# A change to a kernel

A Trainium2 kernel in raw Bass. Each change is traced through the code before it is run; then its result is given, and at the end why.

## The inputs

From the reference program:

~~~python
D_MODEL = 1024
BATCH = 1
SEQ = 512
DEPTH = 2
D_PLE = 256
D_LRU = 3 * D_MODEL // 4
D_RET = 3 * D_MODEL // 4
D_SGU = D_MODEL // 2
D_MIX = D_LRU + D_RET + D_SGU
LRU_BLOCKS = 8
LRU_BLOCK_DIM = D_LRU // LRU_BLOCKS
CONV_WIDTH = 4
LRU_C = 8.0
RET_HEADS = 6
RET_HEAD_DIM = D_RET // RET_HEADS
RET_CHUNK = 128
ROPE_BASE = 10000.0
SGU_GROUPS = 4
SGU_GROUP_DIM = D_SGU // SGU_GROUPS
SGU_CHUNK = 128
D_IN = 2 * D_LRU + 4 * D_RET + 3 * D_SGU
EPS = 1e-6
_first_inputs = first_inputs
_narrow_inputs = first_inputs
DEPTH_2 = 1
GRID_W = 64
CTX_LEN = 256
HEAD_DIM = 128
N_Q_HEADS = 4
N_KV_HEADS = 2
Q_PER_KV = N_Q_HEADS // N_KV_HEADS
ATTN_WIDTH = N_Q_HEADS * HEAD_DIM
KV_WIDTH = N_KV_HEADS * HEAD_DIM
AXIS_DIM = HEAD_DIM // 2
ROPE_THETA = 10000.0
Q_BLOCK = 128
CONV_WIDTH_2 = D_MODEL - ATTN_WIDTH
CONV_K = 3
MIX_WIDTH = ATTN_WIDTH + CONV_WIDTH_2
Q_END = ATTN_WIDTH
K_END = Q_END + KV_WIDTH
KV_END = K_END + KV_WIDTH
CB_END = KV_END + CONV_WIDTH_2
N_EXPERTS = 32
def setup_inputs(seed=0):
    out = dict(first_inputs(seed))
    for name, value in second_inputs(seed + 1).items():
        if name != "x":
            out[name + "_2"] = value
    return out
def setup_inputs(seed=0):
    import zlib
    import numpy as np
    out = dict(_drawn_inputs(seed))
    spreads = {}
    factors = {'lru_b_a': 4.919,
     'lru_b_x': 2.79,
     'g_norm2_2': 3.917,
     'g_q_2': 2.812,
     'b_router_2': 4.48,
     'b_gate_up_2': 6.141,
     'b_down_2': 22.208}
    for name, (base, spread) in spreads.items():
        noise = np.random.default_rng([zlib.crc32(name.encode()), seed]).standard_normal(out[name].shape)
        drawn = base * np.exp(spread * noise) if base else spread * noise
        out[name] = __import__('jax').numpy.asarray(drawn.astype(out[name].dtype))
    for name, factor in factors.items():
        out[name] = (out[name] * factor).astype(out[name].dtype)
    return out
~~~

## The kernel

This version passes the check below. Parts that the changes do not touch are left out, as marked.

~~~python
from contextlib import ExitStack
import numpy as np
# ... lines 3 to 8 stand in the diff
ACT = mybir.ActivationFunctionType
AX = mybir.AxisListType
N_CONST = 9
EPSC = EPS = 1e-6
_LOW = int((2 * np.pi - 6.28125) * 2 ** 21) / 2 ** 21
TWO_PI = (6.28125, _LOW, 2 * np.pi - 6.28125 - _LOW)
P = 128
S = 512
D = 1024
DK = D // P
ST = S // P
L = 2
LRU_T = 768 // P
# ... lines 22 to 27 left out
KEYS = S + CTX
KT = KEYS // P
E_N, TOP = 32, 4
DFF = 1024
LIMIT, ALPHA = 7.0, 1.702
BLOCKS = 48
LIST_ROWS = (BLOCKS + 1) * P
# ... lines 35 to 40 stand in the diff
_n = 0
for _name, _w in (("mix_norm", DK), ("ple_norm", DK), ("conv_w", CONV * LRU_T), ("conv_b", LRU_T),
                  ("b_a", LRU_T), ("b_x", LRU_T), ("lam", LRU_T), ("ret_norm", HEADS),
                  ("decay_rate", LRU_T)):
    PC[_name] = _n
    _n += _w
NPAR = _n
QC = {}
# ... lines 49 to 55 stand in the diff
def q_(par2, name, i=0, n=1):
    return par2[:, QC[name] + i:QC[name] + i + n]
class Groups:
    def __init__(self, nc, ctx, name, banks, order):
        self.full = ctx.enter_context(nc.semaphore(f"{name}_full"))
        self.free = ctx.enter_context(nc.semaphore(f"{name}_free"))
        self.banks, self.order, self.n = banks, order, len(order)
        self.at = {g: i for i, g in enumerate(order)}
        assert len(self.at) == self.n
    def bank(self, g):
        return self.banks[self.at[g] % len(self.banks)]
    def done(self, layer, g):
        return layer * self.n + self.at[g] + 1
# ... lines 69 to 78 left out
PAIRS = lru_pairs()
def build(nc, io, stop=99):
    ctx = ExitStack()
    with ctx:
        def sb(name, shape, dt=F32):
# ... lines 84 to 93 stand in the diff
        cst = sb("cst", [P, E_N + 24])
        cst_i = sb("cst_i", [P, ST * TOP], I32)
        brt = sb("router_bias", [P, E_N])
        cond = sb("cond", [P, DK, 2])
        tri = sb("tri", [P, P])
        par_all = sb("par_all", [P, L, NPAR])
        par = sb("par", [P, NPAR])
        par2 = sb("par2", [P, NPAR2])
        mv = sb("mv", [P, ST, 2])
        bn = sb("bn", [P, ST, 6])
# ... lines 104 to 111 stand in the diff
            assert at[0] + n <= scr_size, at
            v = scr[:, at[0]:at[0] + n]
            at[0] += n
            if len(dims) == 2:
                v = v.rearrange("p (a b) -> p a b", a=dims[0])
            return v
        at = [0]
# ... lines 119 to 133 left out
        at = [0]
# ... lines 135 to 147 left out
        at = [0]
# ... lines 149 to 156 left out
        nblk, pend, pbase, zer, ended = (carve(at, E_N) for _ in range(5))
        gates = carve(at, ST, TOP)
        gsum = carve(at, ST)
        slotf = carve(at, ST * TOP)
# ... lines 161 to 181 stand in the diff
        be_dram = nc.dram_tensor("block_expert", [P, 1], I32, kind="Internal").ap()
        v_order, a_order = [], []
        a_order += ["norm1"] + [f"xl{i}" for i in range(6)]
        v_order += [f"gl{i}" for i in range(6)]
# ... lines 186 to 217 left out
        CV = Groups(nc, ctx, "cv", [0, 1, 2, 3, 4, 5], [f"w{i}" for i in range(DK)] + ["logits", "pos"])
        CA = Groups(nc, ctx, "ca", [6, 7], ["norm2"] + [f"t{i}" for i in range(8)])
# ... lines 220 to 223 left out
        w_in = [sem(f"unit_in{i}") for i in range(RING)]
# ... lines 225 to 229 left out
        pool_turns = sem("pool_turns")
# ... lines 231 to 243 left out
        var_ready = sem("var_ready")
        sgu_std = sem("sgu_std")
        vn2_ready = sem("gating_v_ready")
        mix_ready = sem("mix_ready")
# ... lines 248 to 254 stand in the diff
            (BA, f"vx{ST - 1}"), (BV, f"q{QH - 1}"), (BA, "cb3"), (BA, "cc3"), (BV, "cx3"),
            (CV, "w3"), (CV, "w7"), (CV, "logits")]
        f_ready, fm_ready = sem("x_ready"), sem("x_modulated")
        c_in, cm_ready, cmm_ready = sem("ctx_in"), sem("ctx_scaled"), sem("ctx_modulated")
# ... lines 259 to 271 left out
        list_init, list_out, acc_init = sem("list_init"), sem("list_out"), sem("acc_init")
        ATT_SCALE = float(P) ** -0.5
        SH1, SC1, GT1, SH2, SC2, GT2 = range(0, 48, 8)
        def tail_sp(sp):
            for t in range(RING, UNITS_TAIL):
# ... lines 277 to 282 stand in the diff
            sp.wait_ge(be_ready, 1)
# ... lines 284 to 289 stand in the diff
                pe.wait_ge(w_in[t % RING], 16 * ((L * UNITS_LAYER + t) // RING + 1))
                return ring[:, t % RING, :].rearrange("p (k n) -> p k n", k=DK)
            def slot(t):
                return ring[:, t % RING, :].rearrange("p (k n) -> p k n", k=DK)
# ... lines 294 to 299 left out
            def sums(pool, g, first, n, free_n=True, cols=S):
                pe.wait_ge(pool.free, pool.reusable(0, g))
                for k in range(n):
                    pe.wait_ge(sq2_ready, first + k + 1)
# ... lines 304 to 307 left out
            pe.wait_ge(V.free, L * V.n + len(V.banks))
            pe.wait_ge(A.free, L * A.n + len(A.banks))
# ... lines 310 to 356 left out
            def scores(n):
# ... lines 358 to 362 left out
                mm(ps[:, b + 1, 0:CTX], q, kTa[:, h // 2, S:KEYS], True, True).then_inc(sc_full, 1)
# ... lines 364 to 392 left out
            pe.wait_ge(CV.free, CV.reusable(0, g))
# ... lines 394 to 398 left out
            m.then_inc(CV.full, 1)
            for i in range(8):
                g, t = f"t{i}", i // 2
                pe.wait_ge(CA.free, CA.reusable(0, g))
# ... lines 403 to 405 left out
                m.then_inc(CA.full, 1)
            g = "pos"
            pe.wait_ge(chosen_ready, 1)
            pe.wait_ge(CV.free, CV.reusable(0, g))
# ... lines 410 to 413 left out
            m.then_inc(CV.full, 1)
            experts_pe(pe, mm)
        def tail_act(act, squares, root):
            sk = dict(rd=sq2_ready, fr=sq2_free)
            def copy(out, pool, g, cols=S):
                act.wait_ge(pool.full, pool.done(0, g))
                nc.scalar.activation(out, ps[:, pool.bank(g), 0:cols], ACT.Copy).then_inc(pool.free, 1)
# ... lines 421 to 464 left out
            for n in range(QH * ST):
# ... lines 466 to 469 left out
                s_ = ps[:, b:b + 2, :].rearrange("p a b -> p (a b)")[:, 0:KEYS]
                nc.scalar.activation(prob[:, n % 2, :], s_, ACT.Exp, bias=small[:, 16 + n % 2:17 + n % 2],
                                     scale=ATT_SCALE, accum_out=small[:, 18 + n % 2:19 + n % 2]).then_inc(exp_ready, 1)
# ... lines 473 to 477 left out
            for k in range(DK):
                shift(yT[:, k, :], k, SH2, 0, n2_scaled, k + 1, h2_ready)
            for i in range(8):
                t = i // 2
# ... lines 482 to 487 stand in the diff
        def turned_copy(act, n):
            act.wait_ge(pt_full, n + 1)
            t = n % ST
            src = ps[:, 4:6, :].rearrange("p a b -> p (a b)")[:, 0:KEYS].rearrange("p (j q) -> p j q", j=KT)
            nc.scalar.activation(eT[:, :, t * P:(t + 1) * P], src, ACT.Copy).then_inc(pt_ready, 1)
        def tail_dve(dve, inverse, rope):
            def full(pool, g, cols=S):
                dve.wait_ge(pool.full, pool.done(0, g))
                return ps[:, pool.bank(g), 0:cols]
            dve.sem_inc(BV.free, len(BV.banks))
            dve.sem_inc(BA.free, len(BA.banks))
            dve.sem_inc(std2_free, 2)
            def modulation(j):
                x = full(BV, f"ada{j}")[:, 0:8].rearrange("p (m c) -> p m c", m=4)
                b = q_(par2, "b_ada", 4 * j, 4).unsqueeze(2).to_broadcast([P, 4, 2])
                nc.vector.tensor_tensor(ada[:, 4 * j:4 * j + 4, :], x, b, ALU.add).then_inc(BV.free, 1)
# ... lines 504 to 528 left out
            def head(i, g, gain, out, cols, rotate):
                x = full(BV, g, cols)
                r = inverse(3 + i, std2_ready, 3 + i + 1, std2, cols=cols)
                dst = tmp2[:, 0, :] if rotate else out
                nc.vector.scalar_tensor_tensor(dst, x, q_(par2, gain), r, ALU.mult, ALU.mult)
                dve.drain().then_inc(BV.free, 1)
                dve.sem_inc(std2_free, 1)
# ... lines 536 to 549 left out
            for i in range(4):
# ... lines 551 to 561 left out
                nc.vector.tensor_tensor(mix[:, 12 + i, :], mix[:, 12 + i, :], t, ALU.mult).then_inc(conv_ready, 1)
            def rows_max(n):
                b = 2 * (n % 2)
                dve.wait_ge(sc_full, n + 1)
                s_ = ps[:, b:b + 2, :].rearrange("p a b -> p (a b)")[:, 0:KEYS]
# ... lines 567 to 571 left out
            for n in range(QH * ST):
# ... lines 573 to 582 left out
                if n % ST == ST - 1:
                    h = n // ST
                    dve.wait_ge(o_full, h + 1)
                    nc.vector.tensor_copy(mix[:, 8 + h, :], ps[:, 6, :]).then_inc(o_ready, 1)
            dve.sem_inc(CV.free, len(CV.banks))
            dve.sem_inc(CA.free, len(CA.banks))
            for m in range(DK):
                nc.vector.scalar_tensor_tensor(hT[:, m, :], full(CV, f"w{m}"), ada[:, GT1 + m, 0:1], hT[:, m, :],
                                               ALU.mult, ALU.add).then_inc(h3_ready, 1)
                dve.drain().then_inc(CV.free, 1)
# ... lines 593 to 599 left out
            dve.drain().then_inc(CV.free, 1)
# ... lines 601 to 634 left out
            dve.drain().then_inc(CV.free, 1)
# ... lines 636 to 638 left out
            nc.vector.tensor_scalar(ended, pend, q_(par2, "part"), None, ALU.is_le)
# ... lines 640 to 645 left out
            nc.vector.tensor_scalar(be_i[:], beI, float(E_N - 1), None, ALU.min).then_inc(be_ready, 1)
            nc.vector.tensor_copy(np_i[:], npI[0:1, :]).then_inc(np_ready, 1)
# ... lines 648 to 654 left out
            nc.vector.tensor_copy(ent_i[:, :, 0], cst_i[:])
            nc.vector.tensor_copy(ent_i[:, :, 1].bitcast(F32), gates.rearrange("p t k -> p (t k)"))
            dve.drain()
# ... lines 658 to 798 stand in the diff
                pool.wait_ge(lst_in, count)
                pool.sem_inc(pool_turns, 1)
# ... lines 801 to 823 stand in the diff
                sp.wait_ge(fin_ready, DK + k + 1)
                sp.dma_start(io["out"][k * P:(k + 1) * P, :], hT[:, k, :]).then_inc(out_done, 16)
            sp.wait_ge(out_done, 16 * DK)
        def final_pe(pe, mm):
# ... lines 828 to 839 left out
        def final_act(act):
            act.drain()
            for k in range(DK):
                act.wait_ge(fin_ready, k + 1)
                nc.scalar.activation(xg_flat[:, k * S:(k + 1) * S], hT[:, k, :], ACT.Square).then_inc(sq3_ready, 1)
            act.wait_ge(sq3_ready, DK + 1)
            nc.scalar.activation(glu, ps[:, 6, :], ACT.Sqrt, bias=EPSC, scale=1.0 / D).then_inc(std3_ready, 1)
        def final_dve(dve):
            dve.sem_inc(DV.free, len(DV.banks))
            for k in range(DK):
                dve.wait_ge(DV.full, DV.done(0, f"t{k}"))
                nc.vector.scalar_tensor_tensor(hT[:, k, :], ps[:, DV.bank(f"t{k}"), :], ada[:, GT2 + k, 0:1],
                                               hT[:, k, :], ALU.mult, ALU.add).then_inc(fin_ready, 1)
                dve.drain().then_inc(DV.free, 1)
            dve.wait_ge(std3_ready, 1)
            nc.vector.reciprocal(glu, glu)
            dve.drain()
# ... lines 857 to 863 stand in the diff
            for kt in range(DK):
                sp.dma_start(hT[:, kt, :], io["xT"][kt * P:(kt + 1) * P, :]).then_inc(x_in, 16)
            for s in range(RING):
                sp.dma_start(ring[:, s, :], io["units"][s]).then_inc(w_in[s], 16)
            with sp.Fori(0, L) as layer:
                for u, (pool, g) in enumerate(unit_last):
                    sp.wait_ge(pool.full, pool.done(layer, g))
                    n = layer * UNITS_LAYER + (u + RING)
                    sp.dma_start(ring[:, u % RING, :].unsqueeze(1),
                                 io["units"][bass.ds(n, 1)].rearrange("a p n -> p a n")).then_inc(w_in[u % RING], 16)
# ... lines 874 to 877 left out
        def _(pe):
            pe.wait_ge(const_in, 16 * N_CONST)
            def mm(out, lhsT, rhs, start, stop):
                return pe.matmul(out, lhsT, rhs, start=start, stop=stop)
            def norm_sums(pool, g, layer, first, n, ready, free, buf, cols=S, per=NSQ):
                pe.wait_ge(pool.free, pool.reusable(layer, g))
                for k in range(n):
                    pe.wait_ge(ready, layer * per + first + k + 1)
# ... lines 886 to 899 left out
            with pe.Fori(0, L) as layer:
# ... lines 901 to 919 left out
                for g in range(2):
                    pe.wait_ge(xc_ready, layer * 6 + 3 * g + 3)
                    for m in range(3):
                        ks = [(n, k) for n, (k, mm_) in enumerate(PAIRS) if mm_ == m]
# ... lines 924 to 1000 left out
        def _(act):
# ... lines 1002 to 1006 left out
            nc.scalar.activation(cond[:], q_(par2, "cond", 0, 2 * DK).rearrange("p (k c) -> p k c", k=DK), ACT.Tanh,
                                 scale=0.5).then_inc(prep_a, 1)
# ... lines 1009 to 1011 left out
            def squares(first, n, tile, ready, ready_at, buf, cols=S, free_at=0, rd=None, fr=None):
                for k in range(n):
# ... lines 1014 to 1016 left out
                    nc.scalar.activation(buf[:, (first + k) % 2, 0:cols], tile(k), ACT.Square).then_inc(rd or sq_ready, 1)
# ... lines 1018 to 1094 left out
        def _(dve):
# ... lines 1096 to 1133 left out
            posi, ang, turn, turni = tmp[:, 2, :], tmp[:, 3, :], xc[:, 0, :], xc[:, 1, :]
            nc.vector.tensor_copy(ang, posi.bitcast(I32))
            dve.drain()
            nc.vector.tensor_scalar(ang, ang, q_(par2, "inv_freq"), None, ALU.mult)
# ... lines 1138 to 1155 left out
            nc.vector.tensor_scalar(rsin, rsin, q_(par2, "rope_sign"), None, ALU.mult)
# ... lines 1157 to 1173 left out
            with dve.Fori(0, L) as layer:
# ... lines 1175 to 1205 left out
                for g in range(2):
# ... lines 1207 to 1220 left out
                    dve.wait_ge(A.full, A.done(layer, f"i{3 * g + 2}"))
# ... lines 1222 to 1293 left out
                for j in range(4):
                    x = full(V, f"mx{j}")
                    nc.vector.tensor_tensor(tmp[:, j, :].rearrange("p (c i) -> p c i", c=ST),
                                            x.rearrange("p (c i) -> p c i", c=ST),
                                            bsb[:, j, :].unsqueeze(1).to_broadcast([P, ST, P]),
                                            ALU.add).then_inc(V.free, 1)
# ... lines 1300 to 1303 left out
                for m in range(DK):
                    nc.vector.tensor_tensor(hT[:, m, :], full(V, f"w{m}"), hT[:, m, :], ALU.add).then_inc(h_ready, 1)
# ... lines 1306 to 1311 left out
                for m in range(DK):
# ... lines 1313 to 1317 left out
                    nc.vector.scalar_tensor_tensor(hT[:, m, :], t, 0.5, hT[:, m, :], ALU.mult,
                                                   ALU.add).then_inc(h_ready, 1)
# ... lines 1320 to 1322 left out
        def _(pool):
            for dst, name in ((ident[:], "ident"), (tri[:], "tri"), (before[:], "before"), (cst[:], "cst"),
                              (par_all[:], "par"), (par2[:], "par2"), (cst_i[:], "cst_i")):
                pool.dma_start(dst, io[name]).then_inc(const_in, 16)
            pool.dma_start(decay, io["decay"]).then_inc(const_in, 16)
            pool.dma_start(brt[:], io["b_router"].partition_broadcast(P)).then_inc(const_in, 16)
            pool.dma_start(tmp[:, 2, :].bitcast(I32), io["positions"].partition_broadcast(P)).then_inc(pos_in, 16)
            pool.dma_start(list_dram[:, :], io["list_init"]).then_inc(list_init, 16)
            for t in range(ACC_ROWS // P):
                pool.dma_start(acc_dram[t * P:(t + 1) * P, :], io["zeros"]).then_inc(acc_init, 16)
            for layer in range(L):
                if layer:
                    pool.wait_ge(mix_ready, layer)
                pool.dma_start(lngb[:, 0, :], io["ln_g"][layer].partition_broadcast(P)).then_inc(sgu_in, 16)
                pool.dma_start(lngb[:, 1, :], io["ln_b"][layer].partition_broadcast(P)).then_inc(sgu_in, 16)
                pool.dma_start(bsb, io["b_s"][layer].partition_broadcast(P)).then_inc(sgu_in, 16)
                pool.dma_start(wsT, io["wsT"][layer]).then_inc(sgu_in, 16)
            pool.wait_ge(h_ready, (2 * L + 1) * DK)
# ... lines 1341 to 1346 stand in the diff
            for j in range(ST * TOP):
                nc.gpsimd.indirect_dma_start(out=list_dram[:, :],
                                             out_offset=bass.IndirectOffsetOnAxis(ap=slot_u[:, j:j + 1], axis=0),
                                             in_=ent_i[:, j, :], in_offset=None).then_inc(list_out, 16)
            experts_pool(pool)
def constants():
# ... lines 1353 to 1359 left out
    half = np.arange(64, dtype=f)
    inv = (f(10000.0) ** (-half / f(64))).astype(f)
    inv2 = (f(10000.0) ** (-np.arange(0, 64, 2, dtype=f) / f(64))).astype(f)
    axis, i = p // 64, p % 32
# ... lines 1364 to 1367 left out
    return {
        "ident": np.eye(P, dtype=f), "tri": np.triu(np.ones((P, P), f)), "before": np.triu(np.ones((P, P), f), 1),
        "cst": np.tile(np.concatenate([np.arange(E_N), 2 * np.arange(24)]).astype(f), (P, 1)),
        "cst_i": (p[:, None] + P * (np.arange(ST * TOP) // TOP)[None, :]).astype(np.int32),
        "decay": (decay * P ** -0.5).astype(f),
# ... lines 1373 to 1379 stand in the diff
    return np.moveaxis(v.reshape(*v.shape[:-1], -1, P), -1, 0)
def unit(w, k):
    w = w.reshape(k, P, -1).transpose(1, 0, 2).reshape(P, -1)
    return np.pad(w, ((0, 0), (0, UNIT - w.shape[1])))
def layout(x):
# ... lines 1385 to 1427 left out
    w_moe = np.empty((E_N, 6, P, DK, 512), np.float32)
    for half in range(2):
        for part in range(2):
# ... lines 1431 to 1433 left out
    par = np.concatenate([tiles(X["mix_norm"]), tiles(X["ple_norm"]),
                          tiles(X["lru_conv_w"]).reshape(P, L, -1), tiles(X["lru_conv_b"]), tiles(X["lru_b_a"]),
                          tiles(X["lru_b_x"]), tiles(X["lru_lambda"]), tiles(X["ret_norm"]),
                          np.zeros((P, L, LRU_T), np.float32)], axis=2)
    cond = np.stack([tiles(X["c_2"][0]), tiles(X["c_ctx_2"])], axis=-1).reshape(P, -1)
# ... lines 1439 to 1445 stand in the diff
        "b_moe": np.concatenate([bg, X["b_down_2"][0]], axis=1), "par": par, "par2": par2,
        "b_router": X["b_router_2"][0], "positions": X["positions"][0],
        "ln_g": X["sgu_ln_g"], "ln_b": X["sgu_ln_b"], "b_s": X["sgu_b_s"],
        "wsT": X["sgu_w_s"].transpose(0, 3, 1, 2),
# ... lines 1450 to 1452 left out
def kernel(**inputs):
# ... lines 1454 to 1457 left out
    io = {k[3:]: nc.dram_tensor(k, v.shape, mybir.dt.from_np(v.dtype), kind="ExternalInput").ap()
          for k, v in arrays.items()}
    io["out"] = nc.dram_tensor("out_T", (D, S), F32, kind="ExternalOutput").ap()
# ... lines 1461 to 1463 left out
~~~

## The check

Each version is built for the chip and then run in the instruction-level simulator with its race detector on. The run must end, and the outputs must be finite and agree with the reference within bounds. A version can fail by a data race, a semaphore race, a deadlock, NaN or inf, wrong values, a read of memory that it has not written, or a refusal by the build. The simulator fills memory that was never written with NaN and refuses most reads of bytes that still belong to an earlier tile.

## Change 1, to the kernel above

~~~diff
--- before.py
+++ after.py
@@ -3,6 +3,7 @@
 import concourse.bass as bass
 from concourse import mybir
 F32 = mybir.dt.float32
+F32R = mybir.dt.float32r
 I32 = mybir.dt.int32
 U32 = mybir.dt.uint32
 ALU = mybir.AluOpType
@@ -35,6 +36,12 @@
 ACC_ROWS = S + P
 UNIT = 4096
 RING = 4
+HALF = UNIT // 2
+HALVES = 12
+RAW, SPLIT = 6, 4
+ORDER = [(j, q) for j in range(4) for q in range(2)] + [(4, 0), (5, 0), (4, 1), (5, 1)]
+POOL_LOW = (2, 6, 10)
+DVE_LOW = tuple(h for h in range(HALVES) if h not in POOL_LOW)
 UNITS_LAYER = 20
 UNITS_TAIL = 20
 PC = {}
@@ -49,7 +56,7 @@
 _n = 0
 for _name, _w in (("final_norm", DK), ("b_ada", 48), ("g_norm1", DK), ("g_norm2", DK), ("g_q", 1), ("g_k", 1),
                   ("w_conv", 12), ("g_final", DK), ("cond", 2 * DK), ("inv_freq", 1), ("rope_sign", 1),
-                  ("part", 1)):
+                  ("part", 1), ("part32", 1)):
     QC[_name] = _n
     _n += _w
 NPAR2 = _n
@@ -84,10 +91,7 @@
             return ctx.enter_context(nc.sbuf_tensor(name, shape, dt))
         def sem(name):
             return ctx.enter_context(nc.semaphore(name))
-        ring = sb("ring", [P, RING, UNIT])
-        mix = sb("mix", [P, 16, S])
         hT = sb("hT", [P, DK, S])
-        yT = sb("yT", [P, DK, S])
         ident = sb("ident", [P, P])
         ones = sb("ones", [P, P])
         before = sb("before", [P, P])
@@ -104,8 +108,34 @@
         small = sb("small", [P, 64])
         ada = sb("ada", [P, 48, 2])
         coef = sb("coef", [P, 3, DK])
+        lst = sb("lst", [P, 2, 2], I32)
+        np_i = sb("np_i", [1, 1], I32)
+        be_i = sb("be_i", [P, 1], I32)
+        be_r = sb("be_r", [1, P], I32)
+        slot_u = sb("slot_u", [P, ST * TOP], U32)
+        ent_i = sb("ent_i", [P, ST * TOP, 2], I32)
+        prep = sb("prep", [P, 7, L * LRU_T])
         scr_size = 17700
-        scr = sb("scr", [P, scr_size])
+        early = ExitStack()
+        mix = early.enter_context(nc.sbuf_tensor("mix", [P, 16, S], F32))
+        ring = early.enter_context(nc.sbuf_tensor("ring", [P, RING, UNIT], F32))
+        yT = early.enter_context(nc.sbuf_tensor("yT", [P, DK, S], F32))
+        scr = early.enter_context(nc.sbuf_tensor("scr", [P, scr_size], F32))
+        early.close()
+        raw = sb("raw", [P, RAW, HALF])
+        wsp = sb("w_split", [P, SPLIT, 2, HALF], F32R)
+        hTe = sb("hidden_T", [P, 2, D], F32R)
+        xgT = sb("rows_T", [P, 2, 2, D], F32R)
+        xgy = sb("rows", [P, 4, D])
+        h_sb = sb("hidden", [P, D])
+        act_buf = sb("act_buf", [P, 3, S])
+        b_split = sb("bias_split", [2 * E_N, 3 * D], F32R)
+        sel = sb("expert_rows", [2 * E_N, 2, P], F32R)
+        be_bc = sb("block_experts", [2 * E_N, P])
+        be_bi = sb("block_experts_int", [2 * E_N, P], I32)
+        xg, y_sb = xgy[:, 0:2, :], xgy[:, 2:4, :]
+        b_raw = xgy[0:2 * E_N, 0:3, :].rearrange("p a b -> p (a b)")
+        glu, thb, lin = (act_buf[:, i, :] for i in range(3))
         ps = ctx.enter_context(nc.psum_tensor("ps", [P, 8, 512], F32))
         def carve(at, *dims):
             n = int(np.prod(dims))
@@ -161,21 +191,7 @@
         beI, npI = carve(at, 1), carve(at, 1)
         hot2n = carve(at, 24)
         h2n = carve(at, ST, D)
-        assert at[0] <= scr_size
-        at = [0]
-        xg = carve(at, 2, D)
-        xgT = carve(at, 2, D)
-        h_sb = carve(at, D)
-        hTe = carve(at, D)
-        y_sb = carve(at, 2, D)
-        brow = carve(at, 2, 3 * D)
-        glu, thb, lin = carve(at, S), carve(at, S), carve(at, S)
-        lst = sb("lst", [P, 2, 2], I32)
-        np_i = sb("np_i", [1, 1], I32)
-        be_i = sb("be_i", [P, 1], I32)
-        be_r = sb("be_r", [1, P], I32)
-        slot_u = sb("slot_u", [P, ST * TOP], U32)
-        ent_i = sb("ent_i", [P, ST * TOP, 2], I32)
+        assert at[0] <= 6 * D
         h2_dram = nc.dram_tensor("h2_rows", [S, D], F32, kind="Internal").ap()
         acc_dram = nc.dram_tensor("acc_rows", [ACC_ROWS, D], F32, kind="Internal").ap()
         list_dram = nc.dram_tensor("slot_list", [LIST_ROWS, 2], I32, kind="Internal").ap()
@@ -248,7 +264,6 @@
         pg_ready = sem("ple_gate_ready")
         prep_v, prep_a = sem("prep_v"), sem("prep_a")
         NSQ, NSTD = 22, 8
-        prep = sb("prep", [P, 7, L * LRU_T])
         prep_t, prep_n, prep_w, prep_e, prep_l, prep_c, prep_r = (
             prep[:, i, :].rearrange("p (l t) -> p l t", l=L) for i in range(7))
         tail_last = [(BV, f"ada{j}") for j in range(12)] + [
@@ -277,6 +292,7 @@
                 pool, g = tail_last[t - RING]
                 sp.wait_ge(pool.full, pool.done(0, g))
                 sp.dma_start(ring[:, t % RING, :], io["units"][L * UNITS_LAYER + t]).then_inc(w_in[t % RING], 16)
+            bias_sp(sp)
             for t in range(ST):
                 sp.wait_ge(h2n_ready, t + 1)
                 sp.dma_start(h2_dram[t * P:(t + 1) * P, :], h2n[:, t, :]).then_inc(h2_out, 16)
@@ -284,6 +300,7 @@
             sp.dma_start(be_dram[:, :], be_i[:]).then_inc(be_out, 16)
             sp.wait_ge(be_out, 16)
             sp.dma_start(be_r[:], be_dram.rearrange("p a -> a p")).then_inc(be_in, 16)
+            sp.dma_start(be_bi[:], be_dram.rearrange("p a -> (p a)").partition_broadcast(2 * E_N)).then_inc(be_bc_in, 16)
             experts_sp(sp)
         def tail_pe(pe, mm):
             def need(t):
@@ -482,6 +499,7 @@
                 copy(h2n[:, t, (i % 2) * S:(i % 2 + 1) * S], CA, f"t{i}")
                 if i % 2:
                     act.drain().then_inc(h2n_ready, 1)
+            bias_act(act)
             act.wait_ge(gate_d, 1)
             nc.scalar.activation(gates, gates, ACT.Exp).then_inc(gate_exp, 1)
             experts_act(act)
@@ -658,141 +676,210 @@
             nc.vector.tensor_copy(slot_u[:], slotf)
             dve.drain().then_inc(ent_ready, 1)
             experts_dve(dve)
-        n_in = [sem(f"expert_unit{j}") for j in range(6)]
-        brow_in = [sem(f"bias_in{j}") for j in range(2)]
+        raw_in = [sem(f"half_in{j}") for j in range(RAW)]
+        bias_in, bias_high, bias_split, be_bc_in = (sem(n) for n in ("bias_in", "bias_high", "bias_split", "be_bc_in"))
         lst_in, xg_in = sem("slots_in"), sem("rows_in")
-        gu_full, dn_full, t_full, t_out = sem("gu_full"), sem("dn_full"), sem("t_full"), sem("t_out")
+        high = sem("high_ready")
+        low_v, low_p = sem("low_ready_v"), sem("low_ready_p")
+        used = sem("half_used")
+        t_full, t_high, t_out = sem("t_full"), sem("t_high"), sem("t_out")
+        sel_ready = sem("sel_ready")
         glu_ready, th2_ready, act_ready = sem("glu_ready"), sem("tanh_ready"), sem("act_ready")
         ye_ready, scattered, y_free = sem("ye_ready"), sem("scattered"), sem("y_free")
         acc_in, fin_ready, out_done, z_ready = sem("acc_in"), sem("fin_ready"), sem("out_done"), sem("z_ready")
         sq3_ready, std3_ready = sem("sq3_ready"), sem("std3_ready")
-        def eslot(j):
-            if j < RING:
-                return ring[:, j, :].rearrange("p (k n) -> p k n", k=DK)
-            return mix[:, 8 * (j - RING):8 * (j - RING + 1), :]
-        def eslot_flat(j):
-            return ring[:, j, :] if j < RING else mix[:, 8 * (j - RING):8 * (j - RING + 1), :].rearrange("p a b -> p (a b)")
         def block_pairs(eng):
             eng.wait_ge(np_ready, 1)
             return eng.value_load(np_i[0:1, 0:1], min_val=1, max_val=BLOCKS // 2)
+        def low_done(b, h):
+            s_, own = (low_p, POOL_LOW) if h in POOL_LOW else (low_v, DVE_LOW)
+            return s_, len(own) * (b + 1) + own.index(h) + 1
+        def raw_landed(b, h):
+            return raw_in[h % RAW], 16 * (2 * b + h // RAW + 1)
+        def bias_sp(sp):
+            sp.wait_ge(CV.full, CV.done(0, "w7"))
+            for i in range(2):
+                sp.dma_start(b_raw[i * E_N:(i + 1) * E_N, :], io["b_moe"]).then_inc(bias_in, 16)
+        def bias_act(act):
+            act.wait_ge(bias_in, 32)
+            nc.scalar.activation(b_split[:], b_raw, ACT.Copy).then_inc(bias_high, 1)
+        def bias_pool(pool):
+            pool.wait_ge(bias_high, 1)
+            nc.gpsimd.tensor_tensor(b_split[E_N:2 * E_N, :], b_raw[E_N:2 * E_N, :],
+                                    b_split[E_N:2 * E_N, :].bitcast(F32), ALU.subtract).then_inc(bias_split, 1)
+            nc.gpsimd.memset(xgy[:], 0.0)
+            pool.drain()
         def experts_sp(sp):
             sp.wait_ge(be_in, 16)
             n = block_pairs(sp)
             sp.wait_ge(CV.full, CV.n)
+            def load(b, hs):
+                e = sp.value_load(be_r[0:1, bass.ds(b, 1)], min_val=0, max_val=E_N - 1)
+                for h in hs:
+                    j, q = ORDER[h]
+                    before_, hb = (b - 1, h + RAW) if h < RAW else (b, h - RAW)
+                    sp.wait_ge(*low_done(before_, hb))
+                    sp.dma_start(raw[:, h % RAW, :].unsqueeze(1),
+                                 io["w_moe"][bass.ds(6 * e + j, 1), :, q * HALF:(q + 1) * HALF]
+                                 .rearrange("a p n -> p a n")).then_inc(raw_in[h % RAW], 16)
             with sp.Fori(0, n) as i:
                 for s in range(2):
-                    b = 2 * i + s
-                    e = sp.value_load(be_r[0:1, bass.ds(b, 1)], min_val=0, max_val=E_N - 1)
-                    sp.wait_ge(dn_full, 2 * b + 2)
-                    sp.dma_start(brow[0:1, s, :], io["b_moe"][bass.ds(e, 1), :]).then_inc(brow_in[s], 16)
-                    for j in range(6):
-                        if j < 4:
-                            sp.wait_ge(gu_full, 4 * b + j + 1)
-                        else:
-                            sp.wait_ge(dn_full, 2 * b + 4)
-                        sp.dma_start(eslot_flat(j).unsqueeze(1),
-                                     io["w_moe"][bass.ds(6 * e + j, 1)].rearrange("a p n -> p a n")).then_inc(n_in[j], 16)
-            final_sp(sp)
+                    load(2 * i + s, range(HALVES))
+            load(2 * n, range(SPLIT))
+            final_sp(sp, n)
         def experts_pe(pe, mm):
             n = block_pairs(pe)
             pe.wait_ge(CA.free, CA.n + len(CA.banks))
             pe.wait_ge(CV.free, CV.n + len(CV.banks))
-            pe.sem_inc(gu_full, 4)
-            pe.sem_inc(dn_full, 4)
             def turn(src, bank):
                 for j in range(4):
                     m = pe.transpose(ps[:, bank, j * P:(j + 1) * P], src[:, j * P:(j + 1) * P], ident[:])
                 m.then_inc(t_full, 1)
+            def half(b, s, h):
+                j, q = ORDER[h]
+                rows = xgT[:, s] if j < 4 else hTe[:]
+                w = wsp[:, h % SPLIT]
+                if q == 0:
+                    mm(ps[:, j, :], sel[:, s, :], b_split[:, j * S:(j + 1) * S], True, False)
+                pe.wait_ge(high, HALVES * b + h + 1)
+                for k in range(4):
+                    at_ = (4 * q + k) * P
+                    for part in range(2):
+                        mm(ps[:, j, :], rows[:, part, at_:at_ + P], w[:, 0, k * S:(k + 1) * S], False, False)
+                pe.wait_ge(*low_done(b, h))
+                for k in range(4):
+                    at_ = (4 * q + k) * P
+                    m = mm(ps[:, j, :], rows[:, 0, at_:at_ + P], w[:, 1, k * S:(k + 1) * S], False,
+                           q == 1 and k == 3)
+                m.then_inc(used, 1)
+            pe.wait_ge(bias_split, 1)
             pe.wait_ge(xg_in, 16)
             turn(xg[:, 0, 0:S], 6)
             turn(xg[:, 0, S:D], 7)
             with pe.Fori(0, n) as i:
                 for s in range(2):
                     b = 2 * i + s
+                    pe.wait_ge(sel_ready, b + 1)
+                    pe.wait_ge(t_out, 4 * b + 1)
+                    half(b, s, 0)
                     pe.wait_ge(t_out, 4 * b + 2)
-                    pe.wait_ge(brow_in[s], 16 * i + 16)
-                    def first(j):
-                        pe.wait_ge(n_in[j], 16 * b + 16)
-                        w = eslot(j)
-                        mm(ps[:, j, :], ones[0:1, :], brow[0:1, s, j * S:(j + 1) * S], True, False)
-                        for k in range(DK):
-                            m = mm(ps[:, j, :], xgT[:, s, k * P:(k + 1) * P], w[:, k, :], False, k == DK - 1)
-                        m.then_inc(gu_full, 1)
-                    def second(ks):
-                        for j in range(2):
-                            if ks[0] == 0:
-                                pe.wait_ge(n_in[4 + j], 16 * b + 16)
-                                mm(ps[:, 4 + j, :], ones[0:1, :], brow[0:1, s, (4 + j) * S:(5 + j) * S], True, False)
-                            w = eslot(4 + j)
-                            for k in ks:
-                                m = mm(ps[:, 4 + j, :], hTe[:, k * P:(k + 1) * P], w[:, k, :], False, k == DK - 1)
-                            if ks[-1] == DK - 1:
-                                m.then_inc(dn_full, 1)
-                    for j in range(3):
-                        first(j)
+                    for h in range(1, 6):
+                        half(b, s, h)
                     pe.wait_ge(act_ready, 2 * b + 1)
                     turn(h_sb[:, 0:S], 6)
-                    first(3)
+                    half(b, s, 6)
+                    half(b, s, 7)
                     pe.wait_ge(ye_ready, 2 * b + 2)
                     pe.wait_ge(t_out, 4 * b + 3)
-                    second(range(0, 4))
+                    half(b, s, 8)
+                    half(b, s, 9)
+                    pe.wait_ge(act_ready, 2 * b + 2)
+                    turn(h_sb[:, S:D], 7)
                     pe.wait_ge(xg_in, 16 * b + 32)
                     turn(xg[:, 1 - s, 0:S], 6)
-                    pe.wait_ge(act_ready, 2 * b + 2)
-                    turn(h_sb[:, S:D], 7)
-                    pe.wait_ge(t_out, 4 * b + 5)
-                    second(range(4, 8))
+                    pe.wait_ge(t_out, 4 * b + 4)
+                    half(b, s, 10)
+                    half(b, s, 11)
                     turn(xg[:, 1 - s, S:D], 7)
             final_pe(pe, mm)
         def experts_act(act):
             n = block_pairs(act)
-            def turned_out(dst, bank, at, scale=1.0):
+            def high_part(b, h):
+                act.wait_ge(*raw_landed(b, h))
+                nc.scalar.activation(wsp[:, h % SPLIT, 0], raw[:, h % RAW, :], ACT.Copy).then_inc(high, 1)
+            def turned_high(dst, bank, at, scale=1.0):
                 act.wait_ge(t_full, at)
-                nc.scalar.activation(dst, ps[:, bank, :], ACT.Copy, scale=scale).then_inc(t_out, 1)
-            turned_out(xgT[:, 0, 0:S], 6, 1)
-            turned_out(xgT[:, 0, S:D], 7, 2)
+                nc.scalar.activation(dst, ps[:, bank, :], ACT.Copy, scale=scale).then_inc(t_high, 1)
+            act.wait_ge(CA.full, CA.n)
+            act.wait_ge(CV.full, CV.n)
+            for h in range(SPLIT):
+                high_part(0, h)
+            turned_high(xgT[:, 0, 0, 0:S], 6, 1)
+            turned_high(xgT[:, 0, 0, S:D], 7, 2)
             with act.Fori(0, n) as i:
                 for s in range(2):
                     b = 2 * i + s
-                    act.wait_ge(glu_ready, 2 * b + 1)
-                    nc.scalar.activation(thb, glu, ACT.Tanh, scale=ALPHA / 2).then_inc(th2_ready, 1)
-                    turned_out(hTe[:, 0:S], 6, 4 * b + 3, 0.5)
-                    act.wait_ge(glu_ready, 2 * b + 2)
-                    nc.scalar.activation(thb, glu, ACT.Tanh, scale=ALPHA / 2).then_inc(th2_ready, 1)
-                    turned_out(xgT[:, 1 - s, 0:S], 6, 4 * b + 4)
-                    turned_out(hTe[:, S:D], 7, 4 * b + 5, 0.5)
-                    turned_out(xgT[:, 1 - s, S:D], 7, 4 * b + 6)
+                    for h in range(HALVES):
+                        act.wait_ge(used, HALVES * b + h + 1)
+                        if h in (2, 6):
+                            act.wait_ge(glu_ready, 2 * b + 1 + h // 6)
+                            nc.scalar.activation(thb, glu, ACT.Tanh, scale=ALPHA / 2).then_inc(th2_ready, 1)
+                        if h == 5:
+                            turned_high(hTe[:, 0, 0:S], 6, 4 * b + 3, 0.5)
+                        if h == 9:
+                            turned_high(hTe[:, 0, S:D], 7, 4 * b + 4, 0.5)
+                            turned_high(xgT[:, 1 - s, 0, 0:S], 6, 4 * b + 5)
+                        if h == 11:
+                            turned_high(xgT[:, 1 - s, 0, S:D], 7, 4 * b + 6)
+                        high_part(b + (h + SPLIT) // HALVES, (h + SPLIT) % HALVES)
             final_act(act)
+        def low_part(eng, e, b, h):
+            eng.wait_ge(high, HALVES * b + h + 1)
+            e.tensor_tensor(wsp[:, h % SPLIT, 1], raw[:, h % RAW, :], wsp[:, h % SPLIT, 0].bitcast(F32),
+                            ALU.subtract).then_inc(low_p if h in POOL_LOW else low_v, 1)
         def experts_dve(dve):
             n = block_pairs(dve)
             dve.sem_inc(ye_ready, 2)
-            dve.sem_inc(y_free, 2)
+            dve.sem_inc(y_free, 1)
+            dve.sem_inc(low_v, len(DVE_LOW))
+            def turned_low(dst, high_, bank, at, scale=1.0):
+                dve.wait_ge(t_high, at)
+                nc.vector.scalar_tensor_tensor(dst, ps[:, bank, :], scale, high_.bitcast(F32), ALU.mult,
+                                               ALU.subtract).then_inc(t_out, 1)
+            def select(b, s):
+                nc.vector.tensor_scalar(sel[:, s, :], be_bc[:, bass.ds(b, 1)].to_broadcast([2 * E_N, P]),
+                                        q_(par2, "part32")[0:2 * E_N], None, ALU.is_equal).then_inc(sel_ready, 1)
+            for h in range(SPLIT):
+                if h in DVE_LOW:
+                    low_part(dve, nc.vector, 0, h)
+            dve.wait_ge(be_bc_in, 16)
+            nc.vector.tensor_copy(be_bc[:], be_bi[:])
+            dve.drain()
+            select(0, 0)
+            turned_low(xgT[:, 0, 1, 0:S], xgT[:, 0, 0, 0:S], 6, 1)
+            turned_low(xgT[:, 0, 1, S:D], xgT[:, 0, 0, S:D], 7, 2)
             with dve.Fori(0, n) as i:
                 for s in range(2):
                     b = 2 * i + s
-                    for half in range(2):
-                        dve.wait_ge(gu_full, 4 * b + 2 * half + 5)
-                        nc.vector.tensor_scalar(glu, ps[:, 2 * half, :], LIMIT, None, ALU.min).then_inc(glu_ready, 1)
-                        dve.wait_ge(gu_full, 4 * b + 2 * half + 6)
-                        nc.vector.tensor_scalar(lin, ps[:, 2 * half + 1, :], LIMIT, -LIMIT, ALU.min, ALU.max)
-                        dve.wait_ge(th2_ready, 2 * b + half + 1)
-                        nc.vector.scalar_tensor_tensor(glu, thb, 1.0, glu, ALU.add, ALU.mult)
-                        dve.drain()
-                        nc.vector.scalar_tensor_tensor(h_sb[:, half * S:(half + 1) * S], lin, 1.0, glu, ALU.add,
-                                                       ALU.mult).then_inc(act_ready, 1)
-                        dve.drain()
-                    dve.wait_ge(y_free, b + 1)
-                    for half in range(2):
-                        dve.wait_ge(dn_full, 2 * b + half + 5)
-                        nc.vector.tensor_scalar(y_sb[:, s, half * S:(half + 1) * S], ps[:, 4 + half, :],
-                                                lst[:, s, 1:2].bitcast(F32), None, ALU.mult).then_inc(ye_ready, 1)
+                    for h in range(HALVES):
+                        if h in (1, 5):
+                            dve.wait_ge(used, HALVES * b + h + 1)
+                            nc.vector.tensor_scalar(glu, ps[:, h // 2, :], LIMIT, None, ALU.min).then_inc(glu_ready, 1)
+                        if h == 5:
+                            turned_low(hTe[:, 1, 0:S], hTe[:, 0, 0:S], 6, 4 * b + 3, 0.5)
+                        if h in (3, 7):
+                            at_ = h // 4
+                            dve.wait_ge(used, HALVES * b + h + 1)
+                            nc.vector.tensor_scalar(lin, ps[:, h // 2, :], LIMIT, -LIMIT, ALU.min, ALU.max)
+                            dve.wait_ge(th2_ready, 2 * b + at_ + 1)
+                            nc.vector.scalar_tensor_tensor(glu, thb, 1.0, glu, ALU.add, ALU.mult)
+                            dve.drain()
+                            nc.vector.scalar_tensor_tensor(h_sb[:, at_ * S:(at_ + 1) * S], lin, 1.0, glu, ALU.add,
+                                                           ALU.mult).then_inc(act_ready, 1)
+                            dve.drain()
+                        if h == 9:
+                            turned_low(hTe[:, 1, S:D], hTe[:, 0, S:D], 7, 4 * b + 4, 0.5)
+                            turned_low(xgT[:, 1 - s, 1, 0:S], xgT[:, 1 - s, 0, 0:S], 6, 4 * b + 5)
+                            select(b + 1, 1 - s)
+                        if h == 11:
+                            turned_low(xgT[:, 1 - s, 1, S:D], xgT[:, 1 - s, 0, S:D], 7, 4 * b + 6)
+                        if h in (10, 11):
+                            dve.wait_ge(used, HALVES * b + h + 1)
+                            if h == 10:
+                                dve.wait_ge(y_free, b + 1)
+                            at_ = h - 10
+                            nc.vector.tensor_scalar(y_sb[:, s, at_ * S:(at_ + 1) * S], ps[:, 4 + at_, :],
+                                                    lst[:, s, 1:2].bitcast(F32), None, ALU.mult).then_inc(ye_ready, 1)
+                        ahead = (h + SPLIT) % HALVES
+                        if ahead in DVE_LOW:
+                            low_part(dve, nc.vector, b + (h + SPLIT) // HALVES, ahead)
             final_dve(dve)
         def experts_pool(pool):
             n = block_pairs(pool)
+            pool.sem_inc(low_p, len(POOL_LOW))
+            low_part(pool, nc.gpsimd, 0, 2)
             pool.wait_ge(list_out, 16 * ST * TOP)
             pool.wait_ge(h2_out, 16 * ST)
-            nc.gpsimd.memset(xg, 0.0)
-            pool.drain()
             def fetch(b, s, count):
                 pool.dma_start(lst[:, s, :].unsqueeze(1),
                                list_dram.rearrange("(b p) c -> p b c", p=P)[:, bass.ds(b, 1), :]).then_inc(lst_in, 16)
@@ -801,23 +888,35 @@
                 nc.gpsimd.indirect_dma_start(out=xg[:, s, :], out_offset=None, in_=h2_dram[:, :],
                                              in_offset=bass.IndirectOffsetOnAxis(ap=lst[:, s, 0:1].bitcast(U32), axis=0),
                                              bounds_check=S - 1, oob_is_err=False).then_inc(xg_in, 16)
+            def add_rows(s, at):
+                pool.wait_ge(ye_ready, at)
+                pool.sem_inc(pool_turns, 1)
+                nc.gpsimd.indirect_dma_start(out=acc_dram[:, :],
+                                             out_offset=bass.IndirectOffsetOnAxis(ap=lst[:, s, 0:1].bitcast(U32), axis=0),
+                                             in_=y_sb[:, s, :], in_offset=None, compute_op=ALU.add).then_inc(scattered, 16)
             fetch(0, 0, 16)
+            pool.dma_start(lst[:, 1, :], io["list_init"][BLOCKS * P:(BLOCKS + 1) * P, :]).then_inc(lst_in, 16)
+            pool.wait_ge(lst_in, 32)
+            pool.sem_inc(pool_turns, 1)
             with pool.Fori(0, n) as i:
                 for s in range(2):
                     b = 2 * i + s
-                    fetch(b + 1, 1 - s, 16 * b + 32)
-                    pool.wait_ge(ye_ready, 2 * b + 4)
-                    pool.sem_inc(pool_turns, 1)
-                    nc.gpsimd.indirect_dma_start(out=acc_dram[:, :],
-                                                 out_offset=bass.IndirectOffsetOnAxis(ap=lst[:, s, 0:1].bitcast(U32), axis=0),
-                                                 in_=y_sb[:, s, :], in_offset=None, compute_op=ALU.add).then_inc(scattered, 16)
+                    add_rows(1 - s, 2 * b + 2)
+                    low_part(pool, nc.gpsimd, b, 6)
                     pool.wait_ge(scattered, 16 * b + 16)
                     pool.sem_inc(y_free, 1)
+                    fetch(b + 1, 1 - s, 16 * b + 48)
+                    low_part(pool, nc.gpsimd, b, 10)
+                    low_part(pool, nc.gpsimd, b + 1, 2)
+            add_rows(1, 4 * n + 2)
+            pool.wait_ge(scattered, 32 * n + 16)
             pool.wait_ge(xg_in, 32 * n + 16)
             pool.sem_inc(z_ready, 1)
         accn = yT[:].rearrange("p a b -> p (a b)").rearrange("p (t n) -> p t n", t=ST)
-        def final_sp(sp):
+        def final_sp(sp, n):
             sp.wait_ge(z_ready, 1)
+            sp.wait_ge(low_v, len(DVE_LOW) * (2 * n + 1) + 3)
+            sp.wait_ge(low_p, len(POOL_LOW) * (2 * n + 1) + 1)
             for t in range(ST):
                 sp.dma_start(accn[:, t, :], acc_dram[t * P:(t + 1) * P, :]).then_inc(acc_in, 16)
             for k in range(DK):
@@ -857,7 +956,7 @@
             for k in range(DK):
                 nc.vector.scalar_tensor_tensor(hT[:, k, :], hT[:, k, :], q_(par2, "g_final", k), glu, ALU.mult,
                                                ALU.mult).then_inc(fin_ready, 1)
-        xg_flat = scr[:, 0:4 * D]
+        xg_flat = xgy[:].rearrange("p a b -> p (a b)")
         block = ctx.enter_context(nc.Block())
         @block.sync
         def _(sp):
@@ -1341,6 +1440,7 @@
             pool.dma_start(ctxT, io["ctxT"]).then_inc(c_in, 16)
             pool.dma_start(acos, io["axial_cos"]).then_inc(late_in, 16)
             pool.dma_start(asin, io["axial_sin"]).then_inc(late_in, 16)
+            bias_pool(pool)
             pool.wait_ge(list_init, 16)
             pool.wait_ge(acc_init, 16 * (ACC_ROWS // P))
             pool.wait_ge(ent_ready, 1)
@@ -1373,7 +1473,7 @@
         "axial_cos": np.cos(ang).astype(f), "axial_sin": (np.sin(ang) * sign).astype(f),
         "list_init": np.stack([S + slots % P, 0 * slots], 1).astype(np.int32),
         "inv_freq": inv[p % 64][:, None], "rope_sign": np.where(p < 64, 1.0, -1.0).astype(f)[:, None],
-        "part": p.astype(f)[:, None], "zeros": np.zeros((P, D), f),
+        "part": p.astype(f)[:, None], "part32": (p % E_N).astype(f)[:, None], "zeros": np.zeros((P, D), f),
     }
 def tiles(v):
     v = np.asarray(v)
@@ -1439,7 +1539,7 @@
     par2 = np.concatenate([tiles(X["final_norm"]), tiles(X["b_ada_2"][0]), tiles(X["g_norm1_2"][0]),
                            tiles(X["g_norm2_2"][0]), X["g_q_2"][0][:, None], X["g_k_2"][0][:, None],
                            tiles(X["w_conv_2"][0]).reshape(P, -1), tiles(X["g_final_2"]), cond,
-                           c.pop("inv_freq"), c.pop("rope_sign"), c.pop("part")], axis=1)
+                           c.pop("inv_freq"), c.pop("rope_sign"), c.pop("part"), c.pop("part32")], axis=1)
     out = dict(c)
     out.update({
         "xT": X["x"][0].T, "units": np.stack(units), "w_moe": w_moe.reshape(E_N * 6, P, UNIT),
~~~

### Trace

1. Hunks in order.
- Constants: `F32R`, `HALF`=2048, `HALVES`=12, `RAW`=6, `SPLIT`=4, `ORDER`, `POOL_LOW`, `DVE_LOW`; new column `part32` in `par2`.
- `mix`, `ring`, `yT`, `scr` move into `early`, which is closed; `raw`, `wsp`, `hTe`, `xgT`, `xgy`, `h_sb`, `act_buf`, `b_split`, `sel`, `be_bc`, `be_bi` follow.
- The expert carve goes; routing scratch is asserted `<= 6 * D`; `prep` moves up.
- `tail_sp` gains `bias_sp` and the `be_bi` DMA; `tail_act` gains `bias_act`.
- Experts rewritten: semaphores `raw_in`, `high`, `low_v`, `low_p`, `used`, `t_high`, `sel_ready`, `bias_*`; banks 0-7.
- Pool: the scatter lags one block; `final_sp` waits on the lows; `xg_flat` becomes `xgy`; `bias_pool` is called.
- Host: `part32` = p % 32.

2. Space, in 4-byte words from the common base, if the freed range is reused. Old: `mix` 0-8192, `ring` -24576, `yT` -28672, `scr` -46372. New: `raw` -12288, `wsp` -28672, `hTe` -30720, `xgT` -34816, `xgy` -38912, `h_sb` -39936, `act_buf` -41472, `b_split` -44544, `sel` -44800, `be_bc`, `be_bi` -45056. The peak stays 46372. `xgy` begins at `scr` offset 6144, which equals the asserted `6 * D`.

3. Are the overlays ordered? `raw` covers `mix` and ring slot 0; `experts_sp` waits `CV.full, CV.n`. `wsp` covers ring slots 1-3 and `yT`; ACT waits `CA.full, CA.n` and `CV.full, CV.n` before its first `high_part`. `xgT`/`hTe` cover `h2n`; their first write follows `t_full` ← `xg_in` ← Pool's `h2_out` wait. The bias DMA writes `scr` 6144-9216 right after `w7`, while norm2 is still ahead. The carve of norm2's square and std buffers is left out, so this one cannot be settled.

4. Weight counts. `low_v` is seeded 9; DVE does 0,1,3 in the prologue, then 4,5,7,8,9,11,0,1,3 per block, the order of `DVE_LOW`. `low_done(0,4)` = 9+3+1 = 13, the fourth real increment. Pool, seeded 3, does 2, then 6,10,2. `load(0,0)` waits `low_done(-1,6)` = `low_p` ≥ 2, met by the seed; `load(1,0)` waits `low_done(0,6)` = 5, the release of slot 0. `raw_landed(1,7)` = 64, the fourth DMA into slot 1. Each slot has one DMA in flight. At the end `low_v` = 9+3+18n and `low_p` = 3+1+6n, exactly the waits in `final_sp`, so `accn` overwrites `wsp` slot 3 only after its last use.

5. Reuse of `wsp`. `high_part` for half h+4 follows `act.wait_ge(used, HALVES * b + h + 1)`. The matmul raising `used` came after `pe.wait_ge(*low_done(b, h))`, so the low's read of the high part is over too.

6. Deadlock, block 0. PE half 5 → `act_ready` 1 (DVE h=3, after `th2_ready` 1 from ACT h=2, after `glu_ready` 1 from DVE h=1) → turn, `t_full` 3 → ACT h=5 → DVE h=5, `t_out` 3. Half 6 needs Pool's low 6, behind `add_rows(1, 2)`, met by the seed of 2. Half 10 needs low 10, behind `scattered` 16 and `fetch(1)`, both free. ACT h=8 needs `raw` (1,0), which needs low 6 only. `t_full` 4 is hidden/bank 7, 5 is rows/bank 6, 6 is rows/bank 7 on all three engines. Middle blocks add 12, 4 and 2 to these counts; the last is fed by `load(2 * n, range(SPLIT))`. No cycle appears.

7. PSUM. Bank 6: ACT reads, DVE reads after `t_high`, PE rewrites after `t_out` 4b+3 (and 4b+1 for the hidden turn). Bank 7 is rewritten after `t_out` 4b+2 and 4b+4. Banks 0-3 are released through `act_ready`, banks 4-5 through `ye_ready, 2 * b + 2`. Each group opens with the `sel` matmul, start=True, over 128 partitions of its own bank.

8. `lst`, `xg`, `y_sb`. `fetch(b+1)` overwrites `lst[:, 1-s]` after `scattered, 16 * b + 16`. The gathers on `xg_in` do not overlap: `fetch(1)` follows low 6, hence `used` 3, hence PE's `xg_in` 16 wait. `y_free` = 1+b after Pool trip b-1, which scattered block b-2 from the same slot. The dummy scatter reads zeroed `y_sb[:, 1]` into rows ≥ 512. Final totals: `ye_ready` 4n+2, `scattered` and `xg_in` 32n+16, all as waited for.

9. Values and operands. `sel` is 1 in rows e and 32+e, giving bias high plus low. Half q holds k-tiles 4q..4q+3, matching `at_`. The products are high·high, low·high, high·low; the hidden low is 0.5·ps − high. Index 2n ≤ 48 lies inside `be_r` and `be_bc`. Pool touches no PSUM; DVE takes one PSUM input; paired SBUF inputs start on one partition. No DMA has a float32r destination, which the Trainium skill ("DMA: Bandwidth & Descriptors") would confine to GpSimd. On engine writes of float32r the Trainium skill does not say; that, and the register need of the many loop waits, stay open for the build.

10. Neighbours in `bias_pool`. `nc.gpsimd.tensor_tensor(b_split[E_N:2 * E_N, :], b_raw[E_N:2 * E_N, :], ...).then_inc(bias_split, 1)` reads `xgy` partitions 32-63, words 0-3072. The next line, `nc.gpsimd.memset(xgy[:], 0.0)`, writes those bytes. What orders the write after the read? ACT's read of `b_raw` is covered by `pool.wait_ge(bias_high, 1)`. For Pool's own read there is no wait on `bias_split` before the memset, only PE waits for it, and `pool.drain()` stands after the memset. The Trainium skill ("GPSIMD Engine Reference") states that an instruction's completion gates only waiters on its semaphore and does not hold back the next Pool instruction. It also states that a core starts the next instruction after finishing its own share, and cores 2-3 own partitions 32-63 in both, which favours correct bytes on silicon. No semaphore or drain edge joins the pair, however. The old `memset(xg, 0.0)` had no Pool reader before it, so the pair is new.

11. Other same-engine pairs. DVE drains between the `be_bc` copy and `select(0, 0)`, and after each `h_sb` write before `glu` is rewritten. `final_act` drains first, and its `xgy` writes follow `fin_ready` ← `acc_in` ← `z_ready`. The removed waits on `gu_full`, `dn_full`, `n_in`, `brow_in` are replaced by `used`, `high`, the lows, `sel_ready` and `bias_split`.

12. Weighing. Counts, banks and values close. The read-then-memset pair on Pool has no synchronising edge and runs on every schedule, before any expert block; it ranks first among the printed lines. The bias DMA over unseen `scr` buffers is a possible race of the same class, and a build refusal over float32r or registers is possible but unshown. If queue order is accepted for the Pool pair, the version should pass. The forecast is a data race on `xgy` in `bias_pool`.

Verdict before the run: it fails with a data race (chance of passing: 36 in 100).

### Result

The version failed with a data race.

~~~text
RaceCondition: Serialization hazard (Pool instruction with Q7 core 0 writing SBUF partitions 32-47 then Pool instruction with Q7 core 2 writing SBUF partitions 32-47): the earlier instruction is Pool instruction #33 and engine Pool is only synchronized with Pool instructions through #4 when the current instruction issues; two Q7 cores both reading, or both writing, the same 16 SBUF partitions at the same time can corrupt data and hang the Pool engine (seen on trn2 hardware). Make the Pool engine wait for the earlier instruction's completion before it issues the current one.
Earlier instruction:
I-6613 :  PL TensorTensor wait:S[bias_high]>=1 out=[dt.float32r@bias_split_set+98304:[[3072, 32], [1, 3072]]] in=[dt.float32@rows_set+131072:[[4096, 32], [1, 3072]], dt.float32@bias_split_set+98304:[[3072, 32], [1, 3072]]] op=AluOpType.subtract  update:S[bias_split]++1
Current instruction:
I-6614 :  PL Memset out=[dt.float32@rows_set:[[4096, 128], [1, 4096]]] mode=Const constant=0 
~~~

## Trying a fix

Step 10 found this pair, I-6613 and I-6614, but its core mapping was wrong: the subtract starts at partition 32, so Q7 core 0 writes 32-47, where the memset uses core 2. Pool's queue does not separate them; waiting on `bias_split` before the memset does, also covering the `xgy` read.

~~~diff
--- before.py
+++ after.py
@@ -708,4 +708,5 @@
             nc.gpsimd.tensor_tensor(b_split[E_N:2 * E_N, :], b_raw[E_N:2 * E_N, :],
                                     b_split[E_N:2 * E_N, :].bitcast(F32), ALU.subtract).then_inc(bias_split, 1)
+            pool.wait_ge(bias_split, 1)
             nc.gpsimd.memset(xgy[:], 0.0)
             pool.drain()
~~~

`bias_split` rises once, on completion of the subtract, so the wait to 1 is met without any other engine and changes no count or space. Later printed Pool compute spans 128 partitions, as the memset does, so cores match. The bias DMA and `bias_high` precede this stop and raised no error. The expert loops may still hide a race or wrong values, but their counts close in the trace. Chance of passing: 77 in 100.

The patched version passed the check.

The run confirms that waiting for `bias_split` to reach 1 before the memset removes the reported race, and no later fault appeared under this check; the patched version was not run on a chip. This is a cure: Pool itself now waits for the subtract to complete. It gives up only the overlap of the subtract and the memset, which was the fault, and keeps the whole change.

## Why change 1 failed

The deciding rule comes from the message: two Q7 cores must not both write, or both read, the same 16 partitions at once, even where their bytes differ. The Trainium skill ("GPSIMD Engine Reference") agrees that consecutive Pool instructions are no barrier between cores. Before the change, the old `memset(xg, 0.0)` had no such partial-partition compute instruction in front of it. The message says that the pattern was seen on trn2 hardware; this kernel was not run on a chip.

The trace in hindsight. The trace found the right pair by a partly wrong cause. Step 10 decided it, but as a write over `xgy` bytes still being read. Its "cores 2-3 own partitions 32-63 in both" is false: the cores are counted from the operand's start partition, so they own them in the memset, while cores 0-1 do in the subtract. "Favours correct bytes on silicon" falls with it. The counts in steps 2, 4 and 8 recount correctly. Step 3 left the bias DMA open because it rested on left-out lines; the patched version keeps that DMA unchanged and the check reports no race there. Step 9's doubts over float32r and registers are settled for the build.

To carry over. When two Pool compute instructions follow each other and their operands start on different partitions, count the Q7 cores from each operand's own start. If different cores would both read, or both write, the same 16 partitions, check for a drain or a wait on the first one's completion between them, whether or not they share bytes.
